# A change to a kernel

A Trainium2 kernel in raw Bass. Each change is traced through the code before it is run; then its result is given, and at the end why.

## The inputs

From the reference program:

~~~python
D_MODEL = 1024
BATCH = 1
SEQ = 256
DEPTH = 1
DEC_BATCH = 8
DEC_SEQ = 16
PAST_LEN = 128
CHUNK = 64
Q_BLOCK = 128
N_MEM = 256
H_R = 4
DK_R = 64
DV_R = 128
ROPE_BASE = 10000.0
H_F = 8
D_F = 64
H_M = 4
D_M = 128
N_BRANCH = 3
N_GROUPS = 4
E_PER_GROUP = 8
D_EXPERT = 256
TOP_K = 2
EPS = 1e-6
RQK_W = H_R * DK_R
RV_W = H_R * DV_R
FOX_W = H_F * D_F
MEM_W = H_M * D_M
GATE_W = N_BRANCH * D_MODEL
SPLIT_SIZES = (RQK_W, RQK_W, RV_W, RV_W, FOX_W, FOX_W, FOX_W, H_F, MEM_W, GATE_W)
SPLIT_POINTS = tuple(sum(SPLIT_SIZES[:i + 1]) for i in range(len(SPLIT_SIZES) - 1))
N_IN = sum(SPLIT_SIZES)
kernel_name = 'hybrid_retention_fox_hmoe_stream_step'
F32 = jnp.float32
~~~

The reference program's inputs, by name, type and shape:

~~~text
x_prompt: float32 [1, 256, 1024]
x_sample: float32 [8, 16, 1024]
state_ret: float32 [1, 8, 4, 64, 128]
cache_fox_k: float32 [1, 8, 128, 8, 64]
cache_fox_v: float32 [1, 8, 128, 8, 64]
cache_fox_logf: float32 [1, 8, 128, 8]
cache_mem_k: float32 [1, 8, 256, 4, 128]
cache_mem_v: float32 [1, 8, 256, 4, 128]
mem_prompt: float32 [1, 256, 1024]
g_norm1: float32 [1, 1024]
w_in: float32 [1, 1024, 6664]
b_forget: float32 [1, 8]
g_fox_q: float32 [1, 64]
g_fox_k: float32 [1, 64]
g_mem_q: float32 [1, 128]
g_mem_in: float32 [1, 1024]
w_mem_kv: float32 [1, 1024, 1024]
g_mem_k: float32 [1, 128]
g_ret_out: float32 [1, 128]
w_br_ret: float32 [1, 512, 1024]
w_br_fox: float32 [1, 512, 1024]
w_br_mem: float32 [1, 512, 1024]
w_out: float32 [1, 1024, 1024]
g_norm2: float32 [1, 1024]
w_route_group: float32 [1, 1024, 4]
b_route_group: float32 [1, 4]
w_route_expert: float32 [1, 1024, 32]
b_route_expert: float32 [1, 32]
w_exp_gate: float32 [1, 4, 8, 1024, 256]
w_exp_up: float32 [1, 4, 8, 1024, 256]
w_exp_down: float32 [1, 4, 8, 256, 1024]
~~~

## The kernel

This version passes the check below. Parts that the changes do not touch are left out, as marked.

~~~python
from contextlib import ExitStack
import numpy as np
import concourse.bass as bass
from concourse import mybir
ALU = mybir.AluOpType
ACT = mybir.ActivationFunctionType
F32 = mybir.dt.float32
F32R = mybir.dt.float32r
AX = mybir.AxisListType.X
P = 128
D = 1024
KT = D // P
T = 3
TOK = T * P
SEQ, NB, NI, PAST, NMEM = 256, 8, 16, 128, 256
HR, HF, HM = 4, 8, 4
NG, NE, DE = 4, 8, 256
EPS = 1e-6
BIG = 1e30
GRAN = 2 * 512
CHUNKS = ([("mem", 8, 2)] * 2 + [("in", 8, 3)] * 7 + [("gate", 8, 3)] * 6 + [("br", 4, 3)] * 6 + [("out", 8, 3)] * 2)
C_MK, C_MV, C_RQK, C_RV, C_RG, C_FQ, C_FK, C_MQ, C_FV = range(9)
C_GATE, C_BR, C_OUT = 9, 15, 21
FIRST = [sum(c[1] // 2 for c in CHUNKS[:i]) for i in range(len(CHUNKS) + 1)]
NGRAN = FIRST[-1]
RAW_SLOTS, PART_SLOTS = 4, 3
CONST = {}
_at = 0
for _name, _n in (("ident", P), ("upper", P), ("ones", P), ("batchwin", 240), ("maskwin", 240), ("upper_in_batch", P),
                  ("zeros_causal", 256), ("cos", T * 32), ("sin", T * 32), ("decay_s", HR * P), ("kdec", T * HR),
                  ("inbatch", NB), ("headsel", P), ("pick", NI), ("rev4", T * 4), ("rev8", T * 8)):
    CONST[_name] = (_at, _n)
    _at += _n
N_CONST = _at
CONST2 = {}
_at = 0
for _name, _n in (("before", P), ("iota", 256), ("slot", 16), ("first_slot", T * 32), ("quad_slot", 8 * T)):
    CONST2[_name] = (_at, _n)
    _at += _n
N_CONST2 = _at
CAP = P // 2
PAIRS = NG * NE // 2
QUADS = NG * NE // 4
GAIN = {}
# ... lines 45 to 48 left out
N_GAIN = _at
# ... lines 50 to 57 left out
    def granule(g):
        nonlocal split
        while split < min(g + 1 + ahead, NGRAN):
            s.append(("split", split))
            split += 1
        s.append(("k", g))
        s.extend(prep.get(g, []))
# ... lines 65 to 150 left out
MISC = (0, 1, 7)
def moe_schedule():
    s, misc = [], []
    def step(what, a, j):
        s.append((what, a, j, len(misc)))
        misc.append((what, a, j))
# ... lines 157 to 181 left out
def program(nc, io):
    steps, units = schedule()
    moe, misc_steps = moe_schedule()
    NU = len(units)
    ctx = ExitStack()
    with ctx:
        base = (nc.sbuf_base + 31) // 32 * 32
        def at(name, shape, offset, dt=F32):
            return nc.alloc_sbuf_tensor_at(name, shape, dt, offset=base + offset)
        def sem(name):
            return ctx.enter_context(nc.semaphore(name))
        KB = 1024
        o_const = 0
        o_gain = o_const + 4 * N_CONST
        o_small = (o_gain + 4 * N_GAIN + 31) // 32 * 32
        o_h = (o_small + 4 * 560 + 31) // 32 * 32
        o_ot = o_h + 24 * KB
        o_raw = o_ot + 18 * KB
        o_z = o_raw + 4 * GRAN * (RAW_SLOTS + 2 * PART_SLOTS)
        o_mkv = o_z + 42 * KB
        o_turned = o_mkv + 8 * KB
        o_sums = o_turned + 28 * KB
        o_work = o_sums + 5632
        end = o_work + 29 * KB
        assert end <= 212863, end
        const = at("const", [P, N_CONST], o_const)
        gain = at("gain", [P, N_GAIN], o_gain)
        small = at("small", [P, 560], o_small)
        def cst(name):
            a, n = CONST[name]
            return const[:, a:a + n]
        def gn(name):
            a, n = GAIN[name]
            return gain[:, a:a + n]
        used = [0]
        def sm(n):
            a = used[0]
            used[0] += n
            assert used[0] <= 560
            return small[:, a:a + n]
        ident = cst("ident")
# ... lines 223 to 252 left out
        z = at("z", [P, 7, T, 512], o_z)
        xT = at("xT", [P, KT, TOK], o_z)
        memT = at("memT", [P, KT, NMEM], o_z + 12 * KB)
        xtok = at("xtok", [P, T, D], o_z + 20 * KB)
        memtok = at("memtok", [P, 2, D], o_z + 32 * KB)
        mk = at("mk", [P, 2, 512], o_mkv)
        mv = at("mv", [P, 2, 512], o_mkv + 4 * KB)
        rqkT = at("rqkT", [P, 4, TOK], o_turned)
        fqT = at("fqT", [P, 4, TOK], o_turned + 6 * KB)
        fkT = at("fkT", [P, 4, TOK], o_turned + 12 * KB)
        mqT = at("mqT", [P, 4, TOK], o_turned + 18 * KB)
        mkT = at("mkT", [P, 4, NMEM], o_turned + 24 * KB)
        nf_p = at("nf_p", [8, 256], o_sums)
        nf_n = at("nf_n", [8, P], o_sums + 1024)
        nf_c = at("nf_c", [8, NB, P], o_sums + 1536)
        state = at("state", [P, 4, HR, P], o_work)
        kmask = at("kmask", [P, 4, HR, 2, 64], o_work + 8 * KB)
        qmask = at("qmask", [P, 2, 4, P], o_work + 16 * KB)
        sT = at("sT", [P, 2, 512], o_work + 20 * KB)
        osq = at("osq", [P, TOK], o_work + 24 * KB)
        orow = at("orow", [P, TOK], o_work + 24 * KB + 1536)
        qdup = at("qdup", [P, HR, P], o_work + 27 * KB)
        stp = at("stp", [P, 2, P], o_work + 24 * KB)
        foxc = [at(f"foxc{i}", [P, 1024], (o_work + 4 * KB * i) if i < 3 else o_mkv) for i in range(4)]
        qb_f = at("qb_f", [P, 2, 640], o_work + 12 * KB)
        s_sb = at("s_sb", [P, 2, 256], o_work + 17 * KB)
        p_sb = at("p_sb", [P, 2, 256], o_work + 19 * KB)
        pT = at("pT", [P, 2, 256], o_work + 21 * KB)
        qb_m = at("qb_m", [P, 4, 320], o_work + 23 * KB)
        wgu = [at(f"wgu{i}", [P, 4096], o_z + 24 * KB * i) for i in range(4)]
        wdn = [at(f"wdn{i}", [P, 2048], o_z + 24 * KB * i + 16 * KB) for i in range(4)]
# ... lines 284 to 293 left out
        pick = at("pick_rows", [P, 2, T, 256], o_h + 6 * KB, F32R)
# ... lines 295 to 309 left out
        def cst2(name):
            a, n = CONST2[name]
            return const2[:, a:a + n]
        ps = ctx.enter_context(nc.psum_tensor("banks", [P, 8, 512], F32))
# ... lines 314 to 319 left out
        fqs_psum, fqs_ready, qdup_ready, kmask_ready, ret_s, ret_m, ret_q, ret_o = (sem(n) for n in ("fqs_psum", "fqs_ready", "qdup_ready", "kmask_ready", "ret_s", "ret_m", "ret_q", "ret_o"))
        ret_sq, ret_rows, ret_t, ret_te, st_ready, st_done, work_zero, qb_ready = (sem(n) for n in ("ret_sq", "ret_rows", "ret_t", "ret_te", "st_ready", "st_done", "work_zero", "qb_ready"))
        u_s, u_max, u_exp, u_p, u_T, u_Te, u_v, u_oe = (sem(n) for n in ("u_s", "u_max", "u_exp", "u_p", "u_T", "u_Te", "u_v", "u_oe"))
        gate_ready, br_mul, br_add, mt_ready, mt_hi, mt_evac, x2_ready, ss2_ready, rstd2_ready = (sem(n) for n in ("gate_ready", "br_mul", "br_add", "mt_ready", "mt_hi", "mt_evac", "x2_ready", "ss2_ready", "rstd2_ready"))
        x2t_ready, x2t_even, x2t_odd, lg_ready, route_in, route_exp, taken_ready, rank_ready, slots_ready = (sem(n) for n in ("x2t_ready", "x2t_even", "x2t_odd", "lg_ready", "route_in", "route_exp", "taken_ready", "rank_ready", "slots_ready"))
        rows_ready, rows_out, xhi_ready, xparts_ready, pick_ready, xg_ready, xs_ready, gu_ready = (sem(n) for n in ("rows_ready", "rows_out", "xhi_ready", "xparts_ready", "pick_ready", "xg_ready", "xs_ready", "gu_ready"))
        silu_ready, h_ready, hT_ready, hT_evac, dn_ready, yhi_ready, ylo_ready, back_ready = (sem(n) for n in ("silu_ready", "h_ready", "hT_ready", "hT_evac", "dn_ready", "yhi_ready", "ylo_ready", "back_ready"))
        overflow_ready, ov_x, ov_xT, ov_gu, ov_silu, ov_hd, ov_tr = (sem(n) for n in ("overflow_ready", "ov_x", "ov_xT", "ov_gu", "ov_silu", "ov_hd", "ov_tr"))
        ov_hTe, ov_down, ov_acc = (sem(n) for n in ("ov_hTe", "ov_down", "ov_acc"))
        ov_w = [sem(f"ov_w{i}") for i in range(2)]
        sc_ready, acc_done, dve_step, pool_step, act_step = (sem(n) for n in ("sc_ready", "acc_done", "dve_step", "pool_step", "act_step"))
        raw_in = [sem(f"raw_in{i}") for i in range(RAW_SLOTS)]
        foxc_in = [sem(f"foxc_in{i}") for i in range(4)]
        memk_in = [sem(f"memk_in{i}") for i in range(4)]
        memv_in = [sem(f"memv_in{i}") for i in range(4)]
        tile_evac = [sem(f"tile_evac{t}") for t in range(2)]
        gu_half, ot_hi, ot_lo = sem("gu_half"), sem("ot_hi"), sem("ot_lo")
        wgu_in = [[sem(f"wgu_in{i}_{half}") for i in range(4)] for half in range(2)]
        wdn_in = [sem(f"wdn_in{i}") for i in range(4)]
        class Chain:
            def __init__(self, eng, s):
                self.eng, self.s, self.n = eng, s, 0
            def __call__(self, ins):
                self.n += 1
                ins.then_inc(self.s, 1)
                self.eng.wait_ge(self.s, self.n)
        I32 = mybir.dt.int32
        def rsqrt(dve, chain, out, x, n):
            tmp = newton[:, 0:n]
            chain(dve.tensor_scalar(tmp.bitcast(I32), x.bitcast(I32), 1, None, ALU.logical_shift_right))
            chain(dve.tensor_scalar(out.bitcast(I32), tmp.bitcast(I32), -1.0, float(0x5F3759DF), ALU.mult, ALU.add))
            for step in range(3):
                chain(dve.tensor_tensor(tmp, out, out, ALU.mult))
                chain(dve.scalar_tensor_tensor(tmp, tmp, -0.5, x, ALU.mult, ALU.mult))
                ins = dve.scalar_tensor_tensor(out, tmp, 1.5, out, ALU.add, ALU.mult)
                if step < 2:
                    chain(ins)
            return ins
        def bank_of(c, t):
            if c < C_GATE:
                return ((0, 1), (2, 3), (4, 5, 6), (7, 0, 1), (2, 3, 4), (5, 6, 7), (0, 1, 2), (3, 4, 5), (0, 1, 2))[c][t]
            if c < C_BR + 4:
                return t
            return 3 * ((c - C_BR + 1) % 2) + t
        def last_user(c, t):
            for b in range(c - 1, -1, -1):
                for u in range(CHUNKS[b][2]):
                    if bank_of(b, u) == bank_of(c, t):
                        return b, u
            return None
        def wait_bank(pe, c, t):
            if last_user(c, t) is None:
                return
            b, u = last_user(c, t)
            if b >= C_BR:
                pe.wait_ge(br_mul, 3 * (b - C_BR) + u + 1)
            elif u == CHUNKS[b][2] - 1:
                pe.wait_ge(acc_evac, b + 1)
            else:
                pe.wait_ge(tile_evac[u], b + 1 if u == 0 else b - 1)
        chunk_of = [c for c in range(len(CHUNKS)) for _ in range(FIRST[c], FIRST[c + 1])]
        Z_OF = {C_RQK: 0, C_RV: 1, C_RG: 2, C_FQ: 3, C_FK: 4, C_FV: 5, C_MQ: 6}
        GATE_SLOT = [3, 4, 6, 0, 1, 2]
        turns = [(name, j) for name in ("rqk", "fq", "fk", "mq", "mk") for j in range(4)]
        GAMMA_N = [float((1.0 - 2.0 ** (-5.0 - h)) ** NI) for h in range(HR)]
        def group_of(i):
            return i // 2 if i < 16 else i - 8
        def last_of(i):
            return i >= 16 or i % 2 == 1
        NGROUP = group_of(NU - 1) + 1
        rqk, rv, rg, fq, fk, fv, mq = (z[:, i, :, :] for i in range(7))
        POSTED = {C_MK: 1, C_RQK: 2, C_RG: 3, C_FQ: 4, C_FK: 5, C_MQ: 6}
        NORMS = {C_MK: (mk[:, :, :], 8, P, "mem_k", 0), C_FQ: (fq, 24, 64, "fox_q", 1), C_FK: (fk, 24, 64, "fox_k", 2), C_MQ: (mq, 12, P, "mem_q", 3)}
        last_norm = [C_MK, C_FQ, C_FK, C_MQ]
        def keys(i):
            return P if units[i][0] == "foxp" and units[i][2] == 0 else 256
        def turn_wait(eng, j):
            eng.wait_ge(odd_turned if j % 2 else even_turned, j // 2 + 1)
        def turn_out(eng, copy, i):
            name, j = turns[i]
            eng.wait_ge(turn_ready, i + 1)
            dst = {"rqk": rqkT, "fq": fqT, "fk": fkT, "mq": mqT, "mk": mkT}[name]
            n = NMEM if name == "mk" else TOK
            scale = {"fq": 64 ** -0.5, "mq": P ** -0.5}.get(name, 1.0)
            copy(dst[:, j, :], ps[:, 3 + i % 5, 0:n], scale).then_inc(odd_turned if i % 2 else even_turned, 1)
        zq = at("zq", [P, T * 512], o_work + 16 * KB)
        scratch = at("scratch", [P, 2, D], o_work)
# ... lines 407 to 410 left out
        def R(n):
            a = rt_used[0]
            rt_used[0] += n
            return rt[:, a:a + n]
# ... lines 415 to 422 left out
        def route(dve, chain):
            def v(a, n):
                return a.rearrange("p (t n) -> p t n", t=T) if n else a
            def wide(a, n):
                return a.unsqueeze(2).to_broadcast([P, T, n])
            def first_best(values, n, mx, tmp, tmp_mx, onehot, rev):
                chain(dve.tensor_reduce(mx, values, AX, ALU.max))
                chain(dve.tensor_tensor(v(tmp, n), values, wide(mx, n), ALU.is_equal))
                chain(dve.tensor_tensor(v(tmp, n), v(tmp, n), v(cst(rev), n), ALU.mult))
                chain(dve.tensor_reduce(tmp_mx, v(tmp, n), AX, ALU.max))
                chain(dve.tensor_tensor(v(onehot, n), v(tmp, n), wide(tmp_mx, n), ALU.is_equal))
            dve.wait_ge(lg_ready, 1)
            L = v(r_l, 36)
# ... lines 436 to 445 left out
            first_best(v(r_le2, 8), 8, r_m2, r_t8, r_x1, r_oh2, "rev8")
            dve.tensor_tensor(r_d2, r_m2, r_m1, ALU.subtract).then_inc(route_in, 1)
            for oh_e, m_e in ((r_oh1, r_m1e), (r_oh2, r_m2e)):
                chain(dve.tensor_tensor(m_e.rearrange("p (t g e) -> p t g e", t=T, g=NG), v(r_oh, 4).unsqueeze(3).to_broadcast([P, T, NG, NE]),
# ... lines 450 to 467 left out
            chain(dve.tensor_reduce(r_full[0:1, :], ps[0:1, 6, 96:128], AX, ALU.max))
            dve.tensor_scalar(overflow[0:1, 0:1], r_full[0:1, :], float(CAP), None, ALU.is_gt).then_inc(overflow_ready, 1)
            q = cst2("quad_slot").rearrange("p (q t) -> p q t", t=T)
            for r_q, r_s in ((r_q1, r_s1), (r_q2, r_s2)):
# ... lines 472 to 476 left out
        def overflow_weights(dve, chain):
            for m_e, r_w in ((r_m1e, r_w1), (r_m2e, r_w2)):
                chain(dve.tensor_tensor(m_e, m_e, r_l[:, 0:96], ALU.mult))
                chain(dve.tensor_tensor(m_e.rearrange("p (t n) -> p t n", t=T), m_e.rearrange("p (t n) -> p t n", t=T),
                                        r_w.unsqueeze(2).to_broadcast([P, T, NG * NE]), ALU.mult))
            chain(dve.tensor_tensor(r_over, r_m1e, r_m2e, ALU.add))
        def if_overflow(eng):
            eng.wait_ge(overflow_ready, 1)
            return eng.If(eng.value_load(overflow[0:1, 0:1], min_val=0, max_val=1))
        @block.sync
        def _(sp):
            def load(dst, src, s):
                sp.dma_start(dst, src).then_inc(s, 16)
            def granule(g):
                old = g - RAW_SLOTS
                if old >= 0:
                    sp.wait_ge(lo_ready, old + 1)
                load(raw[:, g % RAW_SLOTS, :], io["wstream"][g], raw_in[g % RAW_SLOTS])
            def load_pair(p):
                for half in range(2):
                    if p >= 2:
                        sp.wait_ge((gu_half, gu_ready)[half], p - 1)
                    for e in (2 * p, 2 * p + 1):
                        cols = slice(2048 * half, 2048 * half + 2048)
                        load(wgu[e % 4][:, cols], io["wexp"][e, :, cols], wgu_in[half][e % 4])
                if p >= 2:
                    sp.wait_ge(dn_ready, p - 1)
                for e in (2 * p, 2 * p + 1):
                    load(wdn[e % 4][:, :], io["wexp"][e, :, 4096:6144], wdn_in[e % 4])
# ... lines 506 to 583 left out
        def _(act):
            chain = Chain(act, act_step)
            for kind, *arg in steps:
                i = arg[0] if arg else 0
                if kind == "prep_mem":
                    act.wait_ge(s_memT[i // 4], 16)
                    act.wait_ge(s_gk, 16)
                    act.activation(memT_hi[:, i, :], memT[:, i, :], ACT.Copy, scale=gk[:, 8 + i:9 + i]).then_inc(act_hi, 1)
                elif kind == "prep_x":
                    act.wait_ge(s_xT, 16)
                    act.activation(hT_hi[:, i, :], xT[:, i, :], ACT.Copy, scale=gk[:, i:i + 1]).then_inc(act_hi, 1)
                elif kind == "prep_ff":
                    act.wait_ge(s_ffw, 16)
                    act.activation(ffw_hi[:, :], ffw, ACT.Copy).then_inc(act_hi, 1)
                elif kind == "norm1":
                    act.wait_ge(s_memtok, 16)
# ... lines 600 to 605 left out
                elif kind == "split":
                    act.wait_ge(raw_in[i % RAW_SLOTS], 16 * (i // RAW_SLOTS + 1))
                    if i >= PART_SLOTS:
                        act.wait_ge(gran_used, i - PART_SLOTS + 1)
                    act.activation(w_hi[:, i % PART_SLOTS, :], raw[:, i % RAW_SLOTS, :], ACT.Copy).then_inc(hi_ready, 1)
                elif kind == "evac":
                    act.wait_ge(rstd_ready, 1)
# ... lines 613 to 633 left out
                    for t in range(CHUNKS[i][2]):
                        sc = rstd[:, 3 + t:4 + t] if i < C_RQK else rstd[:, t:t + 1]
                        last = t == CHUNKS[i][2] - 1
                        act.activation(dst[:, t, :], ps[:, bank_of(i, t), :], f, scale=sc).then_inc(acc_evac if last else tile_evac[t], 1)
                elif kind == "forget":
                    act.wait_ge(zneg_ready, 1)
                    chain(act.activation(ze, zneg, ACT.Exp))
                    act.activation(zl, ze, ACT.Ln, bias=1.0).then_inc(ln_ready, 1)
                elif kind == "turn":
                    if i % 2 == 0:
                        turn_out(act, lambda o, a, m: act.activation(o, a, ACT.Copy, scale=m), i)
                    if i == 2:
                        act.wait_ge(even_turned, 1)
                        act.wait_ge(odd_turned, 1)
                        for hl in range(2):
                            for b2 in range(2):
                                ins = act.activation(qdup[64 * b2:64 * b2 + 64, hl::2, :], rqkT[64 * hl:64 * hl + 64, 0:2, SEQ:TOK], ACT.Copy)
                        ins.then_inc(qdup_ready, 1)
                elif kind == "decay_sums":
                    act.wait_ge(sums_ready, 1)
                    act.activation(nf_p[:, :], ps[0:8, 3, 0:256], ACT.Copy, scale=-1.0)
                    act.activation(nf_n[:, :], ps[0:8, 3, 256:384], ACT.Copy, scale=-1.0)
                    for q in range(2):
                        act.activation(nf_c[:, 4 * q:4 * q + 4, :], ps[0:8, 4 + q, :].rearrange("p (b j) -> p b j", b=4), ACT.Copy, scale=-1.0)
                    act.activation(fq_col, ps[:, 6, 0:16], ACT.Copy).then_inc(sums_evac, 1)
                elif kind == "ret_o":
                    act.wait_ge(ret_o, i + 1)
                    if i:
                        act.wait_ge(ret_rows, i)
                    act.activation(osq[:, :], ps[:, 6, 0:TOK], ACT.Square, scale=float(P) ** -0.5).then_inc(ret_sq, 1)
                elif kind == "ret_t":
                    act.wait_ge(ret_t, i + 1)
                    act.activation(oT[:, i, :], ps[:, 7, 0:TOK], ACT.Copy).then_inc(ret_te, 1)
                elif kind == "unit_s":
                    act.wait_ge(u_max, i + 1)
                    n = keys(i)
# ... lines 670 to 674 left out
                elif kind == "unit_p":
                    n = keys(i)
                    act.wait_ge(u_T, i + 1)
                    if i >= 2:
                        act.wait_ge(u_v, i - 1)
                    act.activation(pT[:, i % 2, 0:n], ps[:, 5, 0:n], ACT.Copy).then_inc(u_Te, 1)
                elif kind == "unit_v" and last_of(i):
                    act.wait_ge(u_v, i + 1)
# ... lines 683 to 700 left out
                elif kind == "parts":
                    if i == 0:
                        act.wait_ge(ret_te, HR)
                    elif i == 1:
                        act.wait_ge(u_oe, NGROUP - NB // 2)
                        act.wait_ge(qb_ready, NB)
                    else:
                        act.wait_ge(u_oe, NGROUP)
                    for j in range(4 * i, 4 * i + 4):
                        act.activation(oT_hi[:, j, :], oT[:, j, :], ACT.Copy).then_inc(ot_hi, 1)
                elif kind == "gates":
                    act.wait_ge(acc_evac, C_BR)
                    for c in range(6):
                        act.activation(z[:, GATE_SLOT[c], :, :], z[:, GATE_SLOT[c], :, :], ACT.Sigmoid).then_inc(gate_ready, 1)
                elif kind == "turn_merged":
                    for j in range(4 * i, 4 * i + 4):
                        act.wait_ge(mt_ready, j + 1)
                        act.activation(mT_hi[:, j, :], ps[:, 6 + j % 2, 0:TOK], ACT.Copy).then_inc(mt_hi, 1)
                elif kind == "squares2":
                    act.wait_ge(x2_ready, i + 1)
# ... lines 721 to 725 left out
                elif kind == "turn_x2":
                    for j in range(4 * i + 1, 4 * i + 4, 2):
                        act.wait_ge(x2t_ready, j + 1)
                        act.activation(h2T[:, j, :], ps[:, 7, 0:TOK], ACT.Copy, scale=gk[:, 16 + j:17 + j]).then_inc(x2t_odd, 1)
                elif kind == "x_parts":
                    act.wait_ge(rstd2_ready, 1)
                    for t in range(T):
                        act.activation(x_hi[:, t, :], x2[:, t, :], ACT.Copy, scale=rstd2[:, t:t + 1]).then_inc(xhi_ready, 1)
                elif kind == "route":
                    act.wait_ge(route_in, 1)
                    act.activation(r_e4, r_d4, ACT.Exp)
                    act.activation(r_e2, r_d2, ACT.Exp).then_inc(route_exp, 1)
            for what, a, *m in moe:
                if what == "rows_out":
                    act.wait_ge(rows_ready, 1)
                    for j in range(4):
                        act.activation(slotrow[:, j, :], ps[:, j, 0:TOK], ACT.Copy).then_inc(rows_out, 1)
                elif what == "gather":
                    act.wait_ge(xg_ready, 8 * a + m[0] + 1)
                    act.activation(xs[:, a % 2, m[0], :], ps[:, MISC[m[1] % 3], 0:256], ACT.Copy, scale=gk[:, 16 + m[0]:17 + m[0]]).then_inc(xs_ready, 1)
                elif what == "silu":
                    act.wait_ge(gu_ready, a + 1)
# ... lines 748 to 750 left out
                elif what == "y_out":
# ... lines 752 to 754 left out
                    for n in range(2):
                        act.activation(y_hi[:, a % 2, 512 * n:512 * n + 512], ps[:, 5 + n, :], ACT.Copy).then_inc(yhi_ready, 1)
            with if_overflow(act):
                for k in range(KT):
                    act.wait_ge(ov_x, k + 1)
                    act.activation(ov_h2T[:, k, :], ps[:, k, 0:TOK], ACT.Copy, scale=gk[:, 16 + k:17 + k]).then_inc(ov_xT, 1)
                with act.Fori(0, NG * NE) as e:
                    for t in range(T):
                        act.wait_ge(ov_gu, 3 * e + t + 1)
                        act.activation(ov_g[:, t, :], ps[:, t, 0:DE], ACT.Silu).then_inc(ov_silu, 1)
                    for t in range(T):
                        act.wait_ge(ov_tr, 3 * e + t + 1)
                        act.activation(ov_hT[:, t, :], ps[:, 3 + t, 0:DE], ACT.Copy).then_inc(ov_hTe, 1)
            with act.Else():
                pass
        @block.vector
        def _(dve):
            chain = Chain(dve, dve_step)
            for kind, *arg in steps:
                i = arg[0] if arg else 0
                if kind == "prep_mem":
                    dve.wait_ge(act_hi, i + 1)
                    dve.scalar_tensor_tensor(memT_lo[:, i, :], memT[:, i, :], gk[:, 8 + i:9 + i], memT_hi[:, i, :].bitcast(F32),
                                             ALU.mult, ALU.subtract).then_inc(act_lo, 1)
                elif kind == "prep_x":
                    dve.wait_ge(act_hi, KT + i + 1)
                    dve.scalar_tensor_tensor(hT_lo[:, i, :], xT[:, i, :], gk[:, i:i + 1], hT_hi[:, i, :].bitcast(F32),
                                             ALU.mult, ALU.subtract).then_inc(act_lo, 1)
                elif kind == "prep_ff":
                    dve.wait_ge(act_hi, 2 * KT + 1)
                    dve.tensor_tensor(ffw_lo[:, :], ffw, ffw_hi[:, :].bitcast(F32), ALU.subtract).then_inc(act_lo, 1)
                elif kind == "norm1":
                    dve.wait_ge(ss_ready, 5)
                    chain(dve.tensor_scalar(ss, ss, 1.0 / D, EPS, ALU.mult, ALU.add))
                    rsqrt(dve, chain, rstd, ss, 5).then_inc(rstd_ready, 1)
                elif kind == "split":
# ... lines 791 to 793 left out
                    dve.tensor_tensor(w_lo[:, i % PART_SLOTS, :], raw[:, i % RAW_SLOTS, :], w_hi[:, i % PART_SLOTS, :].bitcast(F32),
                                      ALU.subtract).then_inc(lo_ready, 1)
                elif kind == "post" and i in NORMS:
                    _, rows, n, g, order = NORMS[i]
# ... lines 798 to 802 left out
                    rsqrt(dve, chain, hr[:, 0:rows], hs[:, 0:rows], rows).then_inc(hr_ready, 1)
                elif kind == "forget":
                    dve.wait_ge(ff_ready, 1)
                    dve.wait_ge(s_gain, 16)
                    for t in range(T):
                        ins = dve.scalar_tensor_tensor(zf[:, 8 * t:8 * t + 8], ps[:, 6, 8 * t:8 * t + 8], rstd[:, t:t + 1], gn("forget"), ALU.mult, ALU.add)
                    chain(ins)
                    dve.scalar_tensor_tensor(zneg, zf, -1.0, zf, ALU.mult, ALU.min).then_inc(zneg_ready, 1)
                    dve.wait_ge(ln_ready, 1)
                    dve.scalar_tensor_tensor(logf, zf, 0.0, zl, ALU.min, ALU.subtract).then_inc(logf_ready, 1)
                elif kind == "turn" and i % 2 == 1:
                    turn_out(dve, lambda o, a, m: dve.tensor_scalar(o, a, m, None, ALU.mult), i)
                elif kind == "ret_s":
                    dve.wait_ge(ret_s, i + 1)
                    dve.wait_ge(post_done, 6)
                    dve.wait_ge(s_dtab, 16)
                    if i >= 2:
                        dve.wait_ge(ret_o, i - 1)
                    b = 3 + i % 2
                    dve.tensor_tensor(sT[:, i % 2, 0:256], ps[:, b, 0:256], dtab[:, i, :], ALU.mult)
                    dve.tensor_tensor(sT[:, i % 2, 256:384], ps[:, b, 256:384], dtab[:, i, 0:P], ALU.mult)
                    dve.tensor_tensor(sT[:, i % 2, 384:512], ps[:, b, 384:512], cst("decay_s")[:, i * P:(i + 1) * P], ALU.mult).then_inc(ret_m, 1)
                    dve.wait_ge(qdup_ready, 1)
                    dve.wait_ge(s_qtab, 16)
                    dve.tensor_tensor(qmask[:, i % 2, :, :], qdup[:, i, :].unsqueeze(1).to_broadcast([P, 4, P]), qtab[:, i, :, :],
                                      ALU.mult).then_inc(ret_q, 1)
                elif kind == "decay_query":
                    dve.wait_ge(fqs_psum, 1)
                    chain(dve.tensor_tensor(pick8.rearrange("p (b i) -> p b i", b=NB), ps[:, 5, 0:P].rearrange("p (b i) -> p b i", b=NB),
                                            cst("pick").unsqueeze(1).to_broadcast([P, NB, NI]), ALU.mult))
                    dve.tensor_reduce(fq_s, pick8.rearrange("p (b i) -> p b i", b=NB), AX, ALU.add, negate=True).then_inc(fqs_ready, 1)
                elif kind == "ret_o":
                    dve.wait_ge(ret_sq, i + 1)
# ... lines 836 to 841 left out
                    chain(dve.tensor_tensor(rows, ps[:, 6, 0:TOK].rearrange("p (t v) -> p t v", t=T), rg[:, :, i * P:(i + 1) * P], ALU.mult))
                    dve.tensor_tensor(rows, rows, rrs.unsqueeze(2).to_broadcast([P, T, P]), ALU.mult).then_inc(ret_rows, 1)
                elif kind == "ret_state":
                    dve.wait_ge(s_state, 16)
# ... lines 846 to 881 left out
                elif kind == "parts":
                    for j in range(4 * i, 4 * i + 4):
                        dve.wait_ge(ot_hi, j + 1)
                        dve.tensor_tensor(oT_lo[:, j, :], oT[:, j, :], oT_hi[:, j, :].bitcast(F32), ALU.subtract).then_inc(ot_lo, 1)
                elif kind == "turn_merged":
                    for j in range(4 * i, 4 * i + 4):
                        dve.wait_ge(mt_hi, j + 1)
                        dve.tensor_tensor(mT_lo[:, j, :], ps[:, 6 + j % 2, 0:TOK], mT_hi[:, j, :].bitcast(F32), ALU.subtract).then_inc(mt_evac, 1)
                elif kind == "residual":
                    dve.wait_ge(gran_used, FIRST[C_OUT + i + 1])
# ... lines 892 to 907 left out
            for what, a, *m in moe:
# ... lines 909 to 925 left out
                elif what == "y_out":
                    for n in range(2):
# ... lines 928 to 930 left out
                        cols = slice(512 * n, 512 * n + 512)
                        dve.tensor_tensor(y_lo[:, a % 2, cols], ps[:, 5 + n, :], y_hi[:, a % 2, cols].bitcast(F32), ALU.subtract).then_inc(ylo_ready, 1)
                elif what == "hT_out":
                    dve.wait_ge(hT_ready, a + 1)
# ... lines 935 to 943 left out
                elif what == "scatter":
# ... lines 945 to 948 left out
                    if a:
                        dve.wait_ge(acc_done, 6 * (a - 1) + j + 1)
                    dve.tensor_tensor(x2[:, t, cols], ps[:, MISC[m[1] % 3], :], x2[:, t, cols], ALU.add).then_inc(acc_done, 1)
            with if_overflow(dve):
                dve.wait_ge(acc_done, 6 * PAIRS)
                with dve.Fori(0, NG * NE) as e:
# ... lines 955 to 959 left out
                    for j in range(6):
                        t, n = divmod(j, 2)
                        cols = slice(512 * n, 512 * n + 512)
                        dve.wait_ge(ov_down, 6 * e + j + 1)
                        dve.tensor_tensor(x2[:, t, cols], ps[:, j, :], x2[:, t, cols], ALU.add).then_inc(ov_acc, 1)
            with dve.Else():
                pass
        @block.gpsimd
        def _(pool):
            chain = Chain(pool, pool_step)
            def store(dst, src, s):
                pool.dma_start(dst, src).then_inc(s, 16)
            for kind, *arg in steps:
                i = arg[0] if arg else 0
                if kind == "post":
                    pool.wait_ge(acc_evac, i + 1)
                    if POSTED.get(i, 1) > 1:
                        pool.wait_ge(post_done, POSTED[i] - 1)
                    if i in NORMS:
                        rows_ap, rows, n, g, order = NORMS[i]
                        x = rows_ap.rearrange("p t (h n) -> p (t h) n", n=n)
                        sq = zq[:, 0:rows * n].rearrange("p (r n) -> p r n", n=n)
                        if order:
                            pool.wait_ge(hr_ready, order)
                        pool.tensor_tensor(sq, x, x, ALU.mult).then_inc(sq_ready, 1)
                        pool.wait_ge(hr_ready, order + 1)
                        pool.wait_ge(s_gain, 16)
                        chain(pool.tensor_tensor(x, x, hr[:, 0:rows].unsqueeze(2).to_broadcast([P, rows, n]), ALU.mult))
                        pool.tensor_tensor(x, x, gn(g).unsqueeze(1).to_broadcast([P, rows, n]), ALU.mult).then_inc(post_done, 1)
                        if i == C_MK:
                            pool.wait_ge(post_done, POSTED[i])
# ... lines 991 to 1009 left out
                    elif i == C_RG:
                        rows = rg.rearrange("p t (h v) -> p (t h) v", v=P)
                        pool.tensor_tensor(rows, rows, gn("ret").unsqueeze(1).to_broadcast([P, T * HR, P]), ALU.mult).then_inc(post_done, 1)
                    else:
                        if i == C_MV:
# ... lines 1015 to 1043 left out
                elif kind == "unit_s" and i + 1 < NU:
# ... lines 1045 to 1060 left out
                    elif what == "mems":
                        if a >= 2:
                            pool.wait_ge(u_s, i)
                        pool.wait_ge(qb_ready, NB + a)
                        for b2 in range(2):
                            b = 2 * a + b2
# ... lines 1067 to 1081 left out
                elif kind == "x_parts":
                    pool.wait_ge(rstd2_ready, 1)
                    for t in range(T):
                        chain(pool.tensor_scalar(x_scaled[:, t, :], x2[:, t, :], rstd2[:, t:t + 1], None, ALU.mult))
                        pool.wait_ge(xhi_ready, t + 1)
                        pool.tensor_tensor(x_lo[:, t, :], x_scaled[:, t, :], x_hi[:, t, :].bitcast(F32), ALU.subtract).then_inc(xparts_ready, 1)
                        pool.wait_ge(xparts_ready, t + 1)
            for what, a, *m in moe:
# ... lines 1090 to 1104 left out
        def _(pe):
            mm = nc.tensor.matmul
            def parts(out, xh, xl, wh, wl, start, stop):
                mm(out, xh, wh, start=start, stop=False, skip_group_check=True)
                mm(out, xh, wl, start=False, stop=False, skip_group_check=True)
                return mm(out, xl, wh, start=False, stop=stop, skip_group_check=True)
            for kind, *arg in steps:
# ... lines 1112 to 1161 left out
                elif kind == "decay_sums":
# ... lines 1163 to 1168 left out
                    kw = dict(skip_group_check=True)
                    mm(ps[0:8, 3, 0:256], lf[0], up1, start=True, stop=False, **kw)
                    mm(ps[0:8, 3, 128:256], lf[1], cst("upper"), start=False, stop=True, **kw)
                    for b in range(NB):
                        win = cst("batchwin")[:, (NB - 1 - b) * NI:(NB - 1 - b) * NI + P]
                        mm(ps[0:8, 3, 256:384], logc[:, 8 * b:8 * b + 8], win, start=b == 0, stop=False, **kw)
                    mm(ps[0:8, 3, 256:384], lf[2], cst("upper_in_batch"), start=False, stop=True, **kw)
                    for b in range(NB):
                        mm(ps[0:8, 4 + b // 4, (b % 4) * P:(b % 4) * P + P], logc[:, 8 * b:8 * b + 8], cst("upper"), start=True, stop=True, **kw)
                    mm(ps[:, 6, 0:8], cst("upper"), lf[0], start=True, stop=True, **kw)
                    mm(ps[:, 6, 8:16], cst("ones"), lf[0], start=True, stop=False, **kw)
                    mm(ps[:, 6, 8:16], cst("upper"), lf[1], start=False, stop=True, **kw).then_inc(sums_ready, 1)
                elif kind == "decay_query":
                    pe.wait_ge(sums_evac, 1)
                    sel = cst("headsel")[0:8, :]
                    mm(ps[:, 5, 0:P], sel, nf_n[:, :], start=True, stop=True).then_inc(fqs_psum, 1)
                elif kind == "ret_s":
                    h, b = i, 3 + i % 2
                    pe.wait_ge(sums_evac, 1)
                    if h >= 2:
                        pe.wait_ge(ret_m, h - 1)
                    half = slice(64 * (h % 2), 64 * (h % 2) + 64)
                    q, k = rqkT[half, h // 2, :], rqkT[half, 2 + h // 2, :]
                    mm(ps[:, b, 0:256], k[:, 0:P], q[:, 0:256], start=True, stop=True, skip_group_check=True)
                    mm(ps[:, b, 256:384], k[:, P:256], q[:, P:256], start=True, stop=True, skip_group_check=True)
                    mm(ps[:, b, 384:512], k[:, SEQ:TOK], q[:, SEQ:TOK], start=True, stop=True, skip_group_check=True).then_inc(ret_s, 1)
                elif kind == "ret_o":
                    h = i
                    pe.wait_ge(ret_m, h + 1)
                    pe.wait_ge(ret_q, h + 1)
                    pe.wait_ge(s_state, 16)
                    if h:
# ... lines 1201 to 1232 left out
                    ins.then_inc(st_ready, 1)
                elif kind == "unit_s":
                    what, a, t = units[i]
                    bank = ps[:, 3 + i % 2, :]
                    kw = dict(skip_group_check=True)
                    if i == 0:
                        pe.wait_ge(st_done, 5)
                    if i >= 2:
                        pe.wait_ge(u_exp, i - 1)
                    if what == "foxp":
                        n, half = keys(i), slice(64 * (a % 2), 64 * (a % 2) + 64)
                        mm(bank[:, 0:n], fqT[half, a // 2, t * P:(t + 1) * P], fkT[half, a // 2, 0:n], start=True, stop=False, **kw)
                        ins = mm(bank[:, 0:n], ident[0:8, a:a + 1].to_broadcast([8, P]), nf_p[:, 0:n], start=False, stop=True, **kw)
                    elif what == "memp":
                        ins = mm(bank[:, 0:256], mqT[:, a, t * P:(t + 1) * P], mkT[:, a, :], start=True, stop=True, **kw)
                    elif what == "foxs":
                        pe.wait_ge(qb_ready, a + 1)
                        pe.wait_ge(foxc_in[a % 4], 16 * (a // 4 + 1))
                        sel = cst("headsel")[0:8, :]
                        for hp in range(4):
                            mm(bank[:, 0:P], qb_f[:, a % 2, hp * P:(hp + 1) * P], foxc[a % 4][:, hp * P:(hp + 1) * P], start=hp == 0, stop=False, **kw)
                        mm(bank[:, 0:P], sel, nf_c[:, a, :], start=False, stop=True, **kw)
                        for hp in range(4):
                            mm(bank[:, P:256], qb_f[:, a % 2, hp * P:(hp + 1) * P], fkT[:, hp, SEQ:TOK], start=hp == 0, stop=False, **kw)
                        ins = mm(bank[:, P:256], sel, nf_n[:, :], start=False, stop=True, **kw)
                    else:
                        pe.wait_ge(qb_ready, NB + a + 1)
                        for b2 in range(2):
                            b = 2 * a + b2
                            pe.wait_ge(memk_in[b % 4], 16 * (b // 4 + 1))
                            for h in range(HM):
                                ins = mm(ps[64 * b2:64 * b2 + 64, 3 + i % 2, 0:256], qb_m[:, b % 4, 64 * h:64 * h + 64], memk[b % 4][:, 256 * h:256 * h + 256],
                                         start=h == 0, stop=h == 3, **kw)
                    ins.then_inc(u_s, 1)
                elif kind == "unit_p":
                    pe.wait_ge(u_p, i + 1)
                    if i:
                        pe.wait_ge(u_Te, i)
                    for k in range(keys(i) // P):
                        ins = nc.tensor.transpose(ps[:, 5, k * P:(k + 1) * P], p_sb[:, i % 2, k * P:(k + 1) * P], ident)
                    ins.then_inc(u_T, 1)
                elif kind == "unit_v":
# ... lines 1275 to 1335 left out
            def misc_free(m):
                if m >= 3:
                    old, q, j = misc_steps[m - 3]
                    if old == "gather":
                        pe.wait_ge(xs_ready, 8 * q + j + 1)
                    else:
                        pe.wait_ge(acc_done, 6 * q + j + 1)
# ... lines 1343 to 1447 left out
def constants():
    a = np.zeros((P, N_CONST), np.float64)
    p = np.arange(P)
    def put(name, x):
        o, n = CONST[name]
        a[:, o:o + n] = x.reshape(P, n)
    i16, b16 = p % NI, p // NI
# ... lines 1455 to 1465 left out
    zc[:, 128:] = np.where(p[None, :] <= p[:, None], 0.0, -BIG)
    put("zeros_causal", zc)
    pos = np.concatenate([np.arange(SEQ), PAST + i16]).astype(np.float32)
    inv = (np.float32(10000.0) ** (-np.arange(32, dtype=np.float32) / np.float32(32))).astype(np.float32)
    ang = (pos[:, None] * inv[None, :]).astype(np.float32).astype(np.float64).reshape(T, P, 32).transpose(1, 0, 2)
    put("cos", np.cos(ang))
    put("sin", np.sin(ang))
    lg = np.log1p(-2.0 ** (-5.0 - np.arange(HR)))
    scale = 64 ** -0.5
    diff = p[None, :] - p[:, None]
    dec = np.where((diff >= 0)[:, None, :] & (b16[:, None] == b16[None, :])[:, None, :], np.exp(diff[:, None, :] * lg[None, :, None]), 0.0) * scale
    put("decay_s", dec)
    kd = np.concatenate([SEQ - 1 - np.arange(SEQ), NI - 1 - i16]).reshape(T, P).T
    put("kdec", np.exp(kd[:, :, None] * lg[None, None, :]) * scale)
    put("inbatch", (b16[:, None] == np.arange(NB)[None, :]).astype(float))
    put("headsel", (b16[None, :] == p[:, None]).astype(float))
    put("pick", (i16[:, None] == np.arange(NI)[None, :]).astype(float))
    put("rev4", np.tile(4.0 - np.arange(4), (P, T)))
    put("rev8", np.tile(8.0 - np.arange(8), (P, T)))
    i = np.arange(256)
    d2 = i[None, :] - p[:, None]
    dtab = np.where((d2 >= 0)[:, None, :], np.exp(np.maximum(d2, 0)[:, None, :] * lg[None, :, None]), 0.0) * scale
    qt = np.exp((i16[None, :] + 1.0) * lg[:, None])
    own = (2 * np.arange(4)[None, :, None] + (p // 64)[:, None, None]) == b16[None, None, :]
    qtab = qt[None, :, None, :] * own[:, None, :, :]
    c2 = np.zeros((P, N_CONST2))
    e = np.arange(32)
    for name, x in (("before", (p[None, :] > p[:, None]).astype(float)), ("iota", np.tile(np.arange(256), (P, 1))),
                    ("slot", P * np.arange(PAIRS)[None, :] + p[:, None]), ("first_slot", np.tile(CAP * e, (P, T))),
                    ("quad_slot", np.tile(np.repeat(4 * CAP * np.arange(QUADS), T), (P, 1)))):
# ... lines 1496 to 1499 left out
OUTS = [("y", (P, T, D)), ("fox_k", (P, T, 512)), ("fox_v", (P, T, 512)), ("logf", (P, T * 8)), ("mem_k", (P, 2, 512)), ("mem_v", (P, 2, 512)),
        ("state_s", (P, 4, HR, P)), ("state_p", (P, 2, P))]
def kernel(**inputs):
# ... lines 1503 to 1508 left out
    def by_token(a, t):
        return c(a.reshape(t, P, -1).transpose(1, 0, 2))
    def turned(a):
        return c(a.reshape(-1, KT, P).transpose(2, 1, 0))
    def granules(w):
        k, n = w.shape
        return w.reshape(k // 256, 2, P, n // 512, 512).transpose(3, 0, 2, 1, 4).reshape(-1, P, GRAN)
# ... lines 1516 to 1523 left out
    const2, const, dtab, qtab = constants()
# ... lines 1525 to 1533 left out
    arrays = {
        "xT": turned(x), "xtok": by_token(x, T), "memT": turned(mem), "memtok": by_token(mem, 2), "gk": c(gk), "gain": c(np.tile(gain, (P, 1))),
# ... lines 1536 to 1543 left out
    io = {k: nc.dram_tensor(f"in_{k}", v.shape, mybir.dt.from_np(v.dtype), kind="ExternalInput").ap() for k, v in arrays.items()}
    io.update({k: nc.dram_tensor(f"out_{k}", s, F32, kind="ExternalOutput").ap() for k, s in OUTS})
# ... lines 1546 to 1548 left out
    def rows(a):
        return a.transpose(1, 0, 2).reshape(a.shape[0] * a.shape[1], -1)
# ... lines 1551 to 1559 left out
~~~

## The check

Each version is built for the chip and then run in the instruction-level simulator with its race detector on. The run must end, and the outputs must be finite and agree with the reference within bounds. A version can fail by a data race, a semaphore race, a deadlock, NaN or inf, wrong values, a read of memory that it has not written, or a refusal by the build. The simulator fills memory that was never written with NaN and refuses most reads of bytes that still belong to an earlier tile.

## Change 1, to the kernel above

~~~diff
--- before.py
+++ after.py
@@ -28,7 +28,7 @@
 _at = 0
 for _name, _n in (("ident", P), ("upper", P), ("ones", P), ("batchwin", 240), ("maskwin", 240), ("upper_in_batch", P),
                   ("zeros_causal", 256), ("cos", T * 32), ("sin", T * 32), ("decay_s", HR * P), ("kdec", T * HR),
-                  ("inbatch", NB), ("headsel", P), ("pick", NI), ("rev4", T * 4), ("rev8", T * 8)):
+                  ("inbatch", NB), ("headsel", P), ("onehead", HF), ("pick", NI), ("rev4", T * 4), ("rev8", T * 8)):
     CONST[_name] = (_at, _n)
     _at += _n
 N_CONST = _at
@@ -202,7 +202,8 @@
         o_turned = o_mkv + 8 * KB
         o_sums = o_turned + 28 * KB
         o_work = o_sums + 5632
-        end = o_work + 29 * KB
+        o_sel = o_work + 29 * KB
+        end = o_sel + 4 * (P + HF)
         assert end <= 212863, end
         const = at("const", [P, N_CONST], o_const)
         gain = at("gain", [P, N_GAIN], o_gain)
@@ -262,9 +263,13 @@
         fkT = at("fkT", [P, 4, TOK], o_turned + 12 * KB)
         mqT = at("mqT", [P, 4, TOK], o_turned + 18 * KB)
         mkT = at("mkT", [P, 4, NMEM], o_turned + 24 * KB)
-        nf_p = at("nf_p", [8, 256], o_sums)
-        nf_n = at("nf_n", [8, P], o_sums + 1024)
-        nf_c = at("nf_c", [8, NB, P], o_sums + 1536)
+        NF_ROWS = 40
+        nf = at("nf", [P, 256 + P + NB * P], o_sums, F32R)
+        nf_p, nf_n = nf[0:NF_ROWS, 0:256], nf[0:NF_ROWS, 256:384]
+        nf_c = nf[0:NF_ROWS, 384:].rearrange("p (b j) -> p b j", b=NB)
+        nf_hi, nf_lo = nf[0:8, :], nf[32:40, :]
+        sel = at("sel", [P, P + HF], o_sel, F32R)
+        headsel, onehead = sel[0:NF_ROWS, 0:P], sel[0:NF_ROWS, P:P + HF]
         state = at("state", [P, 4, HR, P], o_work)
         kmask = at("kmask", [P, 4, HR, 2, 64], o_work + 8 * KB)
         qmask = at("qmask", [P, 2, 4, P], o_work + 16 * KB)
@@ -333,6 +338,7 @@
         memk_in = [sem(f"memk_in{i}") for i in range(4)]
         memv_in = [sem(f"memv_in{i}") for i in range(4)]
         tile_evac = [sem(f"tile_evac{t}") for t in range(2)]
+        nf_zero, sums_hi, sums_lo = sem("nf_zero"), sem("sums_hi"), sem("sums_lo")
         gu_half, ot_hi, ot_lo = sem("gu_half"), sem("ot_hi"), sem("ot_lo")
         wgu_in = [[sem(f"wgu_in{i}_{half}") for i in range(4)] for half in range(2)]
         wdn_in = [sem(f"wdn_in{i}") for i in range(4)]
@@ -651,10 +657,13 @@
                         ins.then_inc(qdup_ready, 1)
                 elif kind == "decay_sums":
                     act.wait_ge(sums_ready, 1)
-                    act.activation(nf_p[:, :], ps[0:8, 3, 0:256], ACT.Copy, scale=-1.0)
-                    act.activation(nf_n[:, :], ps[0:8, 3, 256:384], ACT.Copy, scale=-1.0)
+                    act.wait_ge(nf_zero, 1)
+                    act.activation(nf_hi[:, 0:384], ps[0:8, 3, 0:384], ACT.Copy, scale=-1.0)
                     for q in range(2):
-                        act.activation(nf_c[:, 4 * q:4 * q + 4, :], ps[0:8, 4 + q, :].rearrange("p (b j) -> p b j", b=4), ACT.Copy, scale=-1.0)
+                        ins = act.activation(nf_hi[:, 384 + 512 * q:896 + 512 * q], ps[0:8, 4 + q, :], ACT.Copy, scale=-1.0)
+                    ins.then_inc(sums_hi, 1)
+                    a = CONST["headsel"][0]
+                    act.activation(sel[0:NF_ROWS, :], const[0:NF_ROWS, a:a + P + HF], ACT.Copy)
                     act.activation(fq_col, ps[:, 6, 0:16], ACT.Copy).then_inc(sums_evac, 1)
                 elif kind == "ret_o":
                     act.wait_ge(ret_o, i + 1)
@@ -812,6 +821,13 @@
                     dve.scalar_tensor_tensor(logf, zf, 0.0, zl, ALU.min, ALU.subtract).then_inc(logf_ready, 1)
                 elif kind == "turn" and i % 2 == 1:
                     turn_out(dve, lambda o, a, m: dve.tensor_scalar(o, a, m, None, ALU.mult), i)
+                elif kind == "decay_sums":
+                    dve.wait_ge(sums_hi, 1)
+                    dve.scalar_tensor_tensor(nf_lo[:, 0:384], ps[0:8, 3, 0:384], -1.0, nf_hi[:, 0:384].bitcast(F32), ALU.mult, ALU.subtract)
+                    for q in range(2):
+                        cols = slice(384 + 512 * q, 896 + 512 * q)
+                        ins = dve.scalar_tensor_tensor(nf_lo[:, cols], ps[0:8, 4 + q, :], -1.0, nf_hi[:, cols].bitcast(F32), ALU.mult, ALU.subtract)
+                    ins.then_inc(sums_lo, 1)
                 elif kind == "ret_s":
                     dve.wait_ge(ret_s, i + 1)
                     dve.wait_ge(post_done, 6)
@@ -969,6 +985,7 @@
             chain = Chain(pool, pool_step)
             def store(dst, src, s):
                 pool.dma_start(dst, src).then_inc(s, 16)
+            pool.memset(nf[0:32, :].bitcast(F32), 0.0).then_inc(nf_zero, 1)
             for kind, *arg in steps:
                 i = arg[0] if arg else 0
                 if kind == "post":
@@ -1180,11 +1197,12 @@
                     mm(ps[:, 6, 8:16], cst("upper"), lf[1], start=False, stop=True, **kw).then_inc(sums_ready, 1)
                 elif kind == "decay_query":
                     pe.wait_ge(sums_evac, 1)
-                    sel = cst("headsel")[0:8, :]
-                    mm(ps[:, 5, 0:P], sel, nf_n[:, :], start=True, stop=True).then_inc(fqs_psum, 1)
+                    pe.wait_ge(sums_lo, 1)
+                    mm(ps[:, 5, 0:P], headsel, nf_n, start=True, stop=True).then_inc(fqs_psum, 1)
                 elif kind == "ret_s":
                     h, b = i, 3 + i % 2
                     pe.wait_ge(sums_evac, 1)
+                    pe.wait_ge(sums_lo, 1)
                     if h >= 2:
                         pe.wait_ge(ret_m, h - 1)
                     half = slice(64 * (h % 2), 64 * (h % 2) + 64)
@@ -1242,19 +1260,18 @@
                     if what == "foxp":
                         n, half = keys(i), slice(64 * (a % 2), 64 * (a % 2) + 64)
                         mm(bank[:, 0:n], fqT[half, a // 2, t * P:(t + 1) * P], fkT[half, a // 2, 0:n], start=True, stop=False, **kw)
-                        ins = mm(bank[:, 0:n], ident[0:8, a:a + 1].to_broadcast([8, P]), nf_p[:, 0:n], start=False, stop=True, **kw)
+                        ins = mm(bank[:, 0:n], onehead[:, a:a + 1].to_broadcast([NF_ROWS, P]), nf_p[:, 0:n], start=False, stop=True, **kw)
                     elif what == "memp":
                         ins = mm(bank[:, 0:256], mqT[:, a, t * P:(t + 1) * P], mkT[:, a, :], start=True, stop=True, **kw)
                     elif what == "foxs":
                         pe.wait_ge(qb_ready, a + 1)
                         pe.wait_ge(foxc_in[a % 4], 16 * (a // 4 + 1))
-                        sel = cst("headsel")[0:8, :]
                         for hp in range(4):
                             mm(bank[:, 0:P], qb_f[:, a % 2, hp * P:(hp + 1) * P], foxc[a % 4][:, hp * P:(hp + 1) * P], start=hp == 0, stop=False, **kw)
-                        mm(bank[:, 0:P], sel, nf_c[:, a, :], start=False, stop=True, **kw)
+                        mm(bank[:, 0:P], headsel, nf_c[:, a, :], start=False, stop=True, **kw)
                         for hp in range(4):
                             mm(bank[:, P:256], qb_f[:, a % 2, hp * P:(hp + 1) * P], fkT[:, hp, SEQ:TOK], start=hp == 0, stop=False, **kw)
-                        ins = mm(bank[:, P:256], sel, nf_n[:, :], start=False, stop=True, **kw)
+                        ins = mm(bank[:, P:256], headsel, nf_n, start=False, stop=True, **kw)
                     else:
                         pe.wait_ge(qb_ready, NB + a + 1)
                         for b2 in range(2):
@@ -1478,7 +1495,8 @@
     kd = np.concatenate([SEQ - 1 - np.arange(SEQ), NI - 1 - i16]).reshape(T, P).T
     put("kdec", np.exp(kd[:, :, None] * lg[None, None, :]) * scale)
     put("inbatch", (b16[:, None] == np.arange(NB)[None, :]).astype(float))
-    put("headsel", (b16[None, :] == p[:, None]).astype(float))
+    put("headsel", (b16[None, :] == p[:, None] % 32).astype(float))
+    put("onehead", (np.arange(HF)[None, :] == p[:, None] % 32).astype(float))
     put("pick", (i16[:, None] == np.arange(NI)[None, :]).astype(float))
     put("rev4", np.tile(4.0 - np.arange(4), (P, T)))
     put("rev8", np.tile(8.0 - np.arange(8), (P, T)))
~~~

### Trace

1. Hunks in order.
- CONST gains `onehead` (8 columns) directly after `headsel`.
- `o_sel` is placed at `o_work + 29 * KB`, and `end` moves up by 4·136 = 544 bytes.
- `nf_p`, `nf_n`, `nf_c` become 40-row views of one F32R tensor `nf`. `nf_hi` is rows 0–7 and `nf_lo` rows 32–39. `sel` (F32R) holds `headsel` and `onehead`.
- New semaphores are `nf_zero`, `sums_hi` and `sums_lo`.
- ACT `decay_sums` writes `nf_hi` from banks 3, 4, 5, copies `sel` from `const`, then writes `fq_col` from bank 6.
- DVE gains a `decay_sums` branch that writes `nf_lo` from banks 3, 4, 5.
- Pool gains a memset of `nf[0:32]` before its loop.
- PE `decay_query` and `ret_s` also wait `sums_lo`. The `foxp` and `foxs` bias matmuls use F32R operands over 40 rows.
- `constants` fills `headsel` and `onehead` with `p % 32`.

2. Space. The old N_CONST is 3·128 + 240 + 240 + 128 + 256 + 96 + 96 + 512 + 12 + 8 + 128 + 16 + 12 + 24 = 2152. The new one is 2160, so 8640 bytes. `small` takes 2240. The KiB blocks are 24 + 18 + 40 + 42 + 8 + 28 + 29 = 189 KiB = 193536, plus 5632 for `nf`, plus 544. That totals 210592 plus the gain bytes. The gain names visible are fox_q 64, fox_k 64, mem_q 128, mem_k 128, ret 128 and forget 8, or 520 floats, 2080 bytes. Then `end` is 212672 against 212863, with no rounding loss (8640 + 2080 = 10720 is a multiple of 32). The GAIN lines are left out, so only the named entries are counted; on those it fits by 191 bytes.

3. Extent of `nf`. 256 + 128 + 8·128 = 1408 floats = 5632 bytes, exactly `o_work - o_sums`. Columns 0:256, 256:384 and 384:1408 match the old offsets 0, 1024 and 1536 bytes. The q loop gives 384:896 and 896:1408, that is batches 0–3 and 4–7. `ps[0:8, 4 + q, :]` supplies 512 columns in batch order, as PE writes `4 + b // 4, (b % 4) * P`. The shapes agree.

4. Are all 40 rows written before a matmul reads them? Rows 0–31 come from `pool.memset(nf[0:32, :]...)`. Rows 0–7 are then overwritten by ACT after `act.wait_ge(nf_zero, 1)`. Rows 32–39 come from three DVE instructions covering 0:384, 384:896 and 896:1408. PE gets the Pool and ACT rows through `sums_evac` and the DVE rows through `sums_lo`. Rows 8–31 are zero, so they carry no NaN into the sum.

5. Selector contents. For `headsel`, `b16[None, :]` is 0..7 and `p % 32` equals it only on rows 0–7 and 32–39 within 40 rows. Each output row j therefore sums hi and lo of head j // 16. `onehead[:, a]` is one at rows a and 32 + a. The slice `const[0:NF_ROWS, a:a + P + HF]` is 136 columns, and `onehead` follows `headsel` in the tuple, so both land correctly. `put("onehead", ...)` supplies [128, 8]. The result is -sum for each head, as before.

6. Is `const` loaded when ACT copies it? ACT waits `sums_ready`, which PE posts after a matmul that reads `cst("upper")` from the same tensor. That operand required the load first on PE; its wait is in lines left out. The chain carries over to ACT.

7. Numerics. hi is ACT's F32R form of -s. DVE computes (ps · -1) - hi and stores the remainder as F32R. Both are multiplied by exact 0 or 1 and added in fp32. This is the same hi/lo form as `w_hi`/`w_lo`, so no material bits disappear.

8. PSUM order. ACT reads banks 3, 4, 5; `ins.then_inc(sums_hi, 1)` sits on the last of these, and the PSUM page of the Trainium skill gives ScalarE a strict FIFO queue. DVE reads 3, 4, 5 only after `sums_hi` is 1. ACT then works on SBUF and bank 6, while DVE is in 3–5. Those are different banks, so the collision rule on that page is not met between the two.

9. Can PE overwrite banks 3–5 under DVE? `decay_query` writes bank 5 after `pe.wait_ge(sums_lo, 1)`. `ret_s` 0 and 1 write banks 3 and 4 after the same wait. Later PE work follows those waits on the PE queue. The step order between `decay_sums` and the first of them is left out, so a step slipped between cannot be judged; both printed consumers of the old `sums_evac` guard received the new wait.

10. Does the DVE branch close a cycle? DVE waits for `sums_hi`, from ACT's same step, which needs `sums_ready` from PE's same step and `nf_zero` from Pool's first instruction, which waits for nothing. No member needs a later DVE step in the printed lines. Each new semaphore has one increment by 1 and waits at 1, so no wait has two possible sources.

11. Do the foxp and foxs reads stay ordered? `unit_s` reads `sel` and `nf` without its own wait, but PE has already passed `sums_evac` and `sums_lo` in its own stream. `sel` is written before the `fq_col` instruction that posts `sums_evac`, on the same ACT queue.

12. Operand legality on DVE. The inputs are one PSUM tensor at partition 0 and one SBUF tensor at partition 0, with SBUF output at 32. The skill page "VectorE: DVE Perf Modes" ties the refusal and the hang to two SBUF inputs in different quadrants; only one SBUF input exists. Writing from one start partition to another already occurs on ACT for `qdup`. Eight rows from 32 stay in a quadrant.

13. Operand legality on PE and Pool. Both matmul sides are F32R, K = 40 from partition 0. Fp32 and F32R matmuls share an accumulation group, but both accumulate fp32 in PSUM with unchanged start flags. Pool touches only SBUF. The memset writes rows 8–31 through an F32 bitcast while PE reads them as F32R; could the builder insist on an F32R producer? Zero needs no rounding, and the Trainium skill does not say how a builder checks this. It remains a residual doubt.

14. Aliases and names. The memset runs at once. Among the printed tensors, `z`, `mk`, `rqkT` to `mkT` end at `o_sums` and `scratch` starts at `o_work`; none lies in between. `wgu[3]` and `wdn[3]` cover `o_z` + 72 to 96 KiB, thus `nf`, but belong to the later expert phase. They stop short of `o_sel`, at about `o_z` + 112.5 KiB. Both local `sel` bindings on PE are removed, so the outer name is not shadowed there.

15. Weighing. The riskiest new access is DVE's second read of banks 3–5, closed by `pe.wait_ge(sums_lo, 1)` in both `decay_query` and `ret_s`. The remaining doubts are the tight space and a builder rule about the bitcast memset. No printed line leads to a failure, so a pass is the forecast.

Verdict before the run: it passes the check (chance of passing: 77 in 100).

### Result

The version failed with a data race.

~~~text
PsumBankConflict: PSUM bank conflict (core 0): PE WRITE(banks) and the earlier PE WRITE(banks) both use PSUM bank 4, partitions 0-31, and nothing orders them: the earlier instruction is PE instruction #996 and engine PE is only synchronized with PE instructions through #993. PSUM collision: two Tensor Engine matmuls from different row tiles (stationary operands at SBUF partitions 64 and 0, tiling mode 64x128) write the same PSUM bank quadrant (partitions 0-127 and 0-127) without ordering. The PE array runs different row tiles of one tiling mode concurrently; on trn2 this is NRT error 1004 (PSUM_COLLISION) at 4 or more fp32 columns per matmul and silently wrong sums at 1-2 columns.
Prior Instruction I-4946 :  PE Matmult out=[dt.float32@banks_set+2048:[[4096, 128], [1, 128]]] in=[dt.float32@fkT_85_set+98304:[[1536, 64], [1, 128]], dt.float32@fqT_84_set+98304:[[1536, 64], [1, 128]]] start_tensor_calc=True stop_tensor_calc=False tile_size=(64, 128) tile_position=(64, 0) 
Current Instruction I-4947 :  PE Matmult out=[dt.float32@banks_set+2048:[[4096, 128], [1, 128]]] in=[dt.float32r@nf_88_set:[[1408, 40], [1, 128]], dt.float32r@sel_89_set+129:[[136, 40], [0, 128]]] start_tensor_calc=False stop_tensor_calc=True tile_size=(64, 128) tile_position=(0, 0)  update:S[u_s]++1
~~~

## Trying a fix

The message names two PE writes to bank 4: I-4946, the `foxp` product for an odd head, reads `fqT` and `fkT` at partitions 64–127, tile (64, 0); I-4947, its bias, reads `sel` and `nf` over 40 rows, tile (0, 0). Both have size (64, 128), so different row tiles of one mode may run together. Before, the bias had `[8, P]`, likely a 32-row tile and another mode. `NF_ROWS = 40` set it off. A repair must put the bias outside the 64-row mode. With 128 rows it spans the array, as the neighbouring `foxs` products do, and every odd head, `decay_query` and `foxs` change through the one constant. Rows 40–127 of `nf` then need zeros, because `headsel` and `onehead` repeat every 32 rows; the memset must cover them.

~~~diff
--- before.py
+++ after.py
@@ -264,5 +264,5 @@
         mqT = at("mqT", [P, 4, TOK], o_turned + 18 * KB)
         mkT = at("mkT", [P, 4, NMEM], o_turned + 24 * KB)
-        NF_ROWS = 40
+        NF_ROWS = P
         nf = at("nf", [P, 256 + P + NB * P], o_sums, F32R)
         nf_p, nf_n = nf[0:NF_ROWS, 0:256], nf[0:NF_ROWS, 256:384]
@@ -986,5 +986,5 @@
             def store(dst, src, s):
                 pool.dma_start(dst, src).then_inc(s, 16)
-            pool.memset(nf[0:32, :].bitcast(F32), 0.0).then_inc(nf_zero, 1)
+            pool.memset(nf[:, :].bitcast(F32), 0.0).then_inc(nf_zero, 1)
             for kind, *arg in steps:
                 i = arg[0] if arg else 0
~~~

The bias becomes a 128-row tile, so it no longer shares the 64x128 mode with the product before it. `nf` and `sel` already span P partitions, so no space is added. The memset now also writes rows 32–39, but DVE follows it through `nf_zero`, ACT and `sums_hi`. The extra rows contribute zero. What remains is a hidden use of those partitions, or a later fault that this one hid; both look unlikely. Chance of passing: 85 in 100.

The patched version passed the check.

The run found no two row tiles of one mode writing one bank and quadrant unordered; the patched version was not run on a chip. It cures the fault; the bias matmuls contract 128 rows, of which 16 hold data. Leaving the 64-row mode was not the only repair, though the text before the patch says that it must be done: a semaphore wait between the two writes, or, for the odd heads, bias operands that start at partition 64, would meet the rule too. The cause's reason for the zeros is incomplete: rows 40–63, 72–95 and 104–127 have selector 0 and still need them, since NaN times 0 is NaN. No run tested either hunk alone.

## Why change 1 failed

The rule is on the PSUM page of the Trainium skill: two TensorE writes from different row tiles of one tiling mode must not meet in one bank and quadrant, and queue order does not keep them apart. Sharing an accumulation group gives no exemption.

Before the change, the bias operand `ident[0:8, ...]` likely took a 32-row mode, so the two matmuls were not row tiles of one mode and the rule did not cover the pair. Even heads start both matmuls at row 0.

The fault would also matter on a chip: that page reports error 1004 at 4 or more fp32 columns, and this matmul has at least 128.

The trace in hindsight. Step 13 is where the check fell short. It says, truly, "Both matmul sides are F32R, K = 40 from partition 0. Fp32 and F32R matmuls share an accumulation group", but for PE it stops at dtype, row count, start partition and flags. It never compared the row tiles of the two matmuls.

The printed code held what was needed: `half = slice(64 * (a % 2), 64 * (a % 2) + 64)` starts at 64 for odd `a`, the bias starts at 0, and both write `bank[:, 0:n]`. The bias operand grew from 8 rows to 40, beyond one 32-row strip.

Step 8 applied the collision rule only between ACT and DVE, step 9 looked at PE against DVE, and step 11 treated the `unit_s` reads as settled by semaphores. No step asked whether two PE writes could collide in one bank. Step 15 then called DVE's second read of banks 3–5 the riskiest access and said that no printed line leads to a failure; both are false.

To carry over. When a change alters the row count or start partition of a matmul operand, or the bank that the matmul writes, compare its row tile and tiling mode with every matmul into the same PSUM bank and quadrant that no wait orders against it, even inside one accumulation group.
